# A change to a kernel

A Trainium2 kernel in Tile. Each change is traced through the code before it is run; then its result is given, and at the end why.

## The inputs

From the reference program:

~~~python
D_MODEL = 2048
BATCH = 1
SEQ = 256
DEPTH = 1
DEC_BATCH = 8
DEC_SEQ = 16
PAST_LEN = 128
CHUNK = 64
D_POOL = D_MODEL
POOL_WINDOWS = (2, 4, 8, 16)
N_POOL_GROUPS = len(POOL_WINDOWS)
POOL_GROUP = D_POOL // N_POOL_GROUPS
POOL_KEEP = max(POOL_WINDOWS) - 1
D_INNER = 2 * D_MODEL
SSD_HEAD_DIM = 64
SSD_HEADS = D_INNER // SSD_HEAD_DIM
SSD_GROUPS = 8
HEADS_PER_GROUP = SSD_HEADS // SSD_GROUPS
D_STATE = 128
CONV_W = 4
D_CONV = D_INNER + 2 * SSD_GROUPS * D_STATE
SSD_CHUNK = CHUNK
NORM_GROUP = D_INNER // SSD_GROUPS
D_FF = 4 * D_MODEL
N_BRANCH = 2
OFF_POOL = 0
OFF_Z = OFF_POOL + D_POOL
OFF_XBC = OFF_Z + D_INNER
OFF_DT = OFF_XBC + D_CONV
OFF_GATE = OFF_DT + SSD_HEADS
IN_COLS = OFF_GATE + N_BRANCH * D_MODEL
EPS = 1e-6
kernel_name = 'hybrid_pool_ssd_stream_step'
_drawn_inputs = setup_inputs
def setup_inputs(seed: int = 0) -> dict:
    key = jax.random.key(seed)
    ks = jax.random.split(key, 24)
    f32 = jnp.float32
    nrm = lambda k, shape, s: jax.random.normal(k, shape, f32) * s
    dt0 = jnp.exp(jax.random.uniform(ks[9], (DEPTH, SSD_HEADS), f32, math.log(1e-3), math.log(1e-1)))
    return {
        'x_prompt': nrm(ks[0], (BATCH, SEQ, D_MODEL), 1.0),
        'x_sample': nrm(ks[1], (DEC_BATCH, DEC_SEQ, D_MODEL), 1.0),
        'state_pool': nrm(ks[2], (DEPTH, DEC_BATCH, POOL_KEEP, D_POOL), 1.0),
        'state_conv': nrm(ks[3], (DEPTH, DEC_BATCH, CONV_W - 1, D_CONV), 1.0),
        'state_ssm': nrm(ks[4], (DEPTH, DEC_BATCH, SSD_HEADS, SSD_HEAD_DIM, D_STATE), 0.1),
        'w_in': nrm(ks[5], (DEPTH, D_MODEL, IN_COLS), D_MODEL ** -0.5),
        'pool_w': nrm(ks[6], (DEPTH, N_POOL_GROUPS, POOL_GROUP, POOL_GROUP), POOL_GROUP ** -0.5),
        'pool_scale': 1.0 + nrm(ks[7], (DEPTH, D_POOL), 0.1),
        'conv_w': nrm(ks[8], (DEPTH, CONV_W, D_CONV), CONV_W ** -0.5),
        'conv_b': nrm(ks[10], (DEPTH, D_CONV), 0.01),
        'dt_bias': dt0 + jnp.log(-jnp.expm1(-dt0)),
        'a_log': jnp.log(jax.random.uniform(ks[11], (DEPTH, SSD_HEADS), f32, 1.0, 16.0)),
        'd_skip': 1.0 + nrm(ks[12], (DEPTH, SSD_HEADS), 0.1),
        'ssd_norm': 1.0 + nrm(ks[13], (DEPTH, D_INNER), 0.1),
        'w_pool_proj': nrm(ks[14], (DEPTH, D_POOL, D_MODEL), D_POOL ** -0.5),
        'w_ssd_proj': nrm(ks[15], (DEPTH, D_INNER, D_MODEL), D_INNER ** -0.5),
        'w_out': nrm(ks[16], (DEPTH, D_MODEL, D_MODEL), D_MODEL ** -0.5),
        'g_mix_pre': 1.0 + nrm(ks[17], (DEPTH, D_MODEL), 0.1),
        'g_mix_post': 1.0 + nrm(ks[18], (DEPTH, D_MODEL), 0.1),
        'w_up': nrm(ks[19], (DEPTH, D_MODEL, D_FF), D_MODEL ** -0.5),
        'w_down': nrm(ks[20], (DEPTH, D_FF, D_MODEL), D_FF ** -0.5),
        'g_mlp_pre': 1.0 + nrm(ks[21], (DEPTH, D_MODEL), 0.1),
        'g_mlp_post': 1.0 + nrm(ks[22], (DEPTH, D_MODEL), 0.1),
    }
def setup_inputs(seed=0):
    import zlib
    import numpy as np
    out = dict(_drawn_inputs(seed))
    spreads = {}
    factors = {'conv_b': 3.425}
    for name, (base, spread) in spreads.items():
        noise = np.random.default_rng([zlib.crc32(name.encode()), seed]).standard_normal(out[name].shape)
        drawn = base * np.exp(spread * noise) if base else spread * noise
        out[name] = __import__('jax').numpy.asarray(drawn.astype(out[name].dtype))
    for name, factor in factors.items():
        out[name] = (out[name] * factor).astype(out[name].dtype)
    return out
~~~

## The kernel

This version passes the check below. Parts that the changes do not touch are left out, as marked.

~~~python
from contextlib import ExitStack, contextmanager, nullcontext
import concourse.bass as bass
import concourse.tile as tile
from concourse import mybir
F32 = mybir.dt.float32
F32R = mybir.dt.float32r
I32 = mybir.dt.int32
AF = mybir.ActivationFunctionType
ALU = mybir.AluOpType
PSUM = bass.MemoryType.PSUM
DRAM = bass.MemoryType.DRAM
P = 128
T = 384
TP = 256
NB = 8
TS_ = 16
DM = 2048
KD = DM // P
G = 8
NH = 64
# ... lines 21 to 27 left out
def build(ctx, tc, io):
    nc = tc.nc
    v, s, te, gp, sy = nc.vector, nc.scalar, nc.tensor, nc.gpsimd, nc.sync
    consts = ctx.enter_context(tc.tile_pool(name="consts", bufs=1))
    wpool = ctx.enter_context(tc.tile_pool(name="wpool", bufs=3))
    psm = ctx.enter_context(tc.tile_pool(name="psm", bufs=2, space=PSUM))
    pss = ctx.enter_context(tc.tile_pool(name="pss", bufs=6, space=PSUM))
    dram = ctx.enter_context(tc.tile_pool(name="dram", bufs=1, space=DRAM))
# ... lines 36 to 40 left out
    def mmtile(name):
        return psm.tile([P, 512], F32, tag="mm", name=name)
    def sstile(name):
        return pss.tile([P, 512], F32, tag="ss", name=name)
# ... lines 45 to 53 left out
        h = wpool.tile([P, 1024], F32R, tag="wh", name=f"wh_{name}")
        l = wpool.tile([P, 1024], F32R, tag="wl", name=f"wl_{name}")
# ... lines 56 to 66 left out
    def woven(a):
        return a.rearrange("p (a n) -> p n a", a=2)
    def pairs(a):
        return a.rearrange("p (n a) -> p n a", a=2)
    def even_odd(a):
        return a.rearrange("p (n a) -> p a n", a=2)
    def halves(a):
        return a.rearrange("p (a n) -> p a n", a=2)
# ... lines 75 to 77 left out
        te.matmul(out, wh, xh, start=first, stop=False, **how)
        te.matmul(out, wh, xl, start=False, stop=False, **how)
        return te.matmul(out, wl, xh, start=False, stop=last, **how)
    last = [None]
    bank = [mmtile]
# ... lines 83 to 92 left out
    def take(src, name):
# ... lines 94 to 97 left out
        got, hl = ready.pop(0)
# ... lines 99 to 102 left out
        for todo in steps:
# ... lines 104 to 107 left out
        for q, src in enumerate(units):
# ... lines 109 to 113 left out
    def moving(o, units, lhs, tail, done, pool=None, own=0, hook=None, mid=None, held=None):
        nk = 2 * len(units)
        n = len(units)
        def mm(b, wh, wl, k, k2):
            t = slice(b * P, b * P + P)
            c = slice(k2 * 512, k2 * 512 + 512)
            mh, ml = lhs[k][0][:, t], lhs[k][1][:, t]
            out, vh, vl = pairs(o[b]), woven(wh[:, c]), woven(wl[:, c])
            te.matmul(out, mh, vh, start=k == 0 and b != held, stop=False, skip_group_check=b == held)
            te.matmul(out, mh, vl, start=False, stop=False, skip_group_check=b == held)
            last[0] = te.matmul(out, ml, vh, start=False, stop=k == nk - 1, skip_group_check=b == held)
        for kp in range(n - tail):
            wh, wl = take(*units[kp])
            with behind(last[0] if chain[0] else None):
                for k2 in range(2):
                    for b in range(3):
                        mm(b, wh, wl, kp * 2 + k2, k2)
            if hook and kp in hook:
                hook[kp]()
        w = [wload(*units[kp]) for kp in range(n - tail, n - own)]
        for kp in range(n - own, n):
            f, name = wfetch(*units[kp])
            h = pool.tile([P, 1024], F32R, name=f"eh_{name}")
            l = pool.tile([P, 1024], F32R, name=f"el_{name}")
            s.activation(h, f, AF.Copy)
            v.tensor_tensor(l, f, h.bitcast(F32), ALU.subtract)
            w.append((h, l))
        for b in range(3):
            for i, (wh, wl) in enumerate(w):
                if mid and (b, i) in mid:
                    mid[b, i]()
                with behind(last[0] if mid else None):
                    for k2 in range(2):
                        mm(b, wh, wl, (n - tail + i) * 2 + k2, k2)
            done(b)
# ... lines 149 to 152 left out
        for _ in range(3):
# ... lines 154 to 163 left out
    def norm_bc(pool, sumsq, n, name, after=None, parts=None):
# ... lines 165 to 191 left out
    pa = pha.enter_context(tc.tile_pool(name="pha", bufs=2, reuse_waits="tile"))
# ... lines 193 to 201 left out
    for _ in range(NWARM):
# ... lines 203 to 233 left out
        s.activation(h, x, AF.Copy, scale=g1)
# ... lines 235 to 243 left out
        h = wpool.tile([P, 1024], F32R, tag="wh", name=f"wh_e{k}")[:, : n * 512]
        l = wpool.tile([P, 1024], F32R, tag="wl", name=f"wl_e{k}")[:, : n * 512]
# ... lines 246 to 283 left out
    for k in range(4, KD, 2):
        xsplit(k)
        xsplit(k + 1)
        hl = esplit(k)
# ... lines 288 to 313 left out
    with tc.tile_pool(name="phc", bufs=1, reuse_waits="tile") as pc, tc.tile_pool(name="phc2", bufs=2, reuse_waits="tile") as pc2:
        pst = pc.tile([P, KD, NB, 15], F32, name="pst")
        gp.dma_start(pst, io["state_pool"])
        bufs = []
# ... lines 318 to 321 left out
        A = [
# ... lines 323 to 325 left out
        def pool_tile(gi, k4):
            k = gi * 4 + k4
            ps = early[k] if k < 5 else proj(in_units(1 + k), xg, f"p{k}")
# ... lines 329 to 379 left out
        def pool_map(gi, after=None):
# ... lines 381 to 395 left out
        def gate_a(i):
            ps = proj([io["w_ga"][i, q] for q in range(2)], xg, f"ga{i}")
# ... lines 398 to 401 left out
        def pool_out(i, sg):
            ps = proj([io["w_pp"][i, q] for q in range(2)], A, f"pp{i}")
            v.tensor_tensor(halves(sg), even_odd(ps), halves(sg), ALU.mult)
            gp.dma_start(ma_scr[i], sg)
        def dt_phase(pb):
            ps = mmtile("pj_dt")[:, :T]
            for q in range(2):
                w = wpool.tile([P, 1024], F32, tag="w", name=f"w_dt{q}")
                hl = wpool.tile([P, 8, 2, NH], F32R, tag="wh", name=f"wh_dt{q}")
# ... lines 411 to 421 left out
            raw, ab, e, t1, t2, q = (n64(x) for x in ("raw", "ab", "e", "t1", "t2", "q"))
# ... lines 423 to 465 left out
        def dt_turn(srcs):
            for r in range(2):
                part = srcs[r * 8 : r * 8 + 8]
# ... lines 469 to 480 left out
        for gi in range(4):
            for k4 in range(4):
                rest = pool_tile(gi, k4)
                if gi == 1 and k4 < 2:
                    waiting.append(rest)
                else:
                    rest()
                if gi and k4 == (gi == 1):
                    if gi == 1:
                        bank[0] = sstile
                        sg = []
                        for i in range(4):
                            sg.append(gate_a(i))
                            if waiting:
                                with later():
                                    waiting.pop(0)()
# ... lines 497 to 500 left out
        for nb in range(4):
# ... lines 502 to 507 left out
    def gate_b(i, pool, tag, hook=None):
        ps = proj([io["w_gb"][i, q] for q in range(2)], xg, f"gb{i}", hook)
# ... lines 510 to 513 left out
        gp.dma_start(gb_scr[i], t)
    with tc.tile_pool(name="phd", bufs=2, reuse_waits="tile") as pd, tc.tile_pool(
        name="phd1", bufs=1, reuse_waits="tile"
    ) as pd1:
        cst_ = pd1.tile([P, 48, 9, 3], F32, name="cstate")
        gp.dma_start(cst_, io["state_conv"])
        cbuf = []
        for i in range(3):
            b = pd1.tile([P, 24, 19], F32, name=f"cbuf{i}")
            gp.memset(b[:, 0, :3], 0.0)
            cbuf.append(b)
        seg = lambda a: a.rearrange("p (b t) -> p b t", b=24)
        ncv = [0]
        def conv_in(ui, c, hook=None):
            ps = proj(in_units(ui), xg, f"x{c}", hook)
            b = cbuf[ncv[0] % 3]
            ncv[0] += 1
            with later():
                for a in range(2):
                    c12 = slice(a * 12, a * 12 + 12)
                    v.tensor_tensor(
                        b[:, c12, 3:],
                        even_odd(ps)[:, a].rearrange("p (b t) -> p b t", b=12),
# ... lines 537 to 539 left out
            with later() if ncv[0] <= 6 else behind(silu[0]):
                s.copy(b[:, 16:, :3], cst_[:, c, 1:])
            s.copy(b[:, 1:16, :3], b[:, 0:15, 16:])
            s.copy(cst_[:, c], b[:, 15:, 16:])
            return b
        silu = [None]
        def taps(b, c, tag, nb):
            a = pd.tile([P, T], F32, tag="cacc", name=f"cacc{c}")
            w = lambda j: vec[:, V_CW + c * 4 + j : V_CW + c * 4 + j + 1]
            s.activation(seg(a), b[:, :, 0:16], AF.Copy, scale=w(0))
            for j in range(1, 4):
                v.scalar_tensor_tensor(
                    out=seg(a), in0=b[:, :, j : j + 16], scalar=w(j), in1=seg(a), op0=ALU.mult, op1=ALU.add
# ... lines 553 to 556 left out
        def conv(ui, c, tag, nb, hook=None):
            return taps(conv_in(ui, c, hook), c, tag, nb)
        def doubled(o, src):
            for q in range(2):
                gp.dma_start(o[q::2], src.rearrange("(l t) n -> t l n", l=2))
        tokd = pd.tile([P, 2, NH], F32, name="tokd", bufs=1)
        gp.dma_start(d_scr, tok[:, 8])
        doubled(tokd, d_scr)
        def turned(src, i, o, od):
            xb, scr = [], t_scr[i]
            def turn():
                xb.append(pd.tile([P, T], F32, tag="xb", name=f"xb{i}"))
                v.transpose(xb[0], src)
            def spread():
                for q in range(4):
                    p32 = slice(q * 32, q * 32 + 32)
                    gp.dma_start(
# ... lines 574 to 577 left out
            nb = o.shape[1]
            def fetch():
                gp.dma_start(o[:, 0], scr[:P])
                rows = scr[P : nb * P].rearrange("(b t) n -> t b n", b=nb - 1)
                gp.dma_start(o[:64, 1:], rows[64:])
                gp.dma_start(o[64:, 1:], rows[:64])
                doubled(od, scr[TP:])
            steps.append(wait + [turn, spread, fetch])
# ... lines 586 to 594 left out
        class Pair:
            pass
        def pload(S):
            S.hs = pd.tile([P, NB, 2 * P], F32, tag="hs", name=f"hs{S.nm}")
            gp.dma_start(S.hs, io["ssm"][S.qd])
        def cload(S):
            S.cbcs = []
            for q in range(2):
                cbc = pd.tile([P, 2, T], F32, tag="cbc", name=f"cbc{S.nm}_{q}")
                s.dma_start(cbc, cum_scr[S.h0 + q * 2 : S.h0 + q * 2 + 2, :].partition_broadcast(P))
                S.cbcs.append(cbc)
        def t_cb(D):
            D.cb = sstile(f"cb{D.g}")
            for sb, t0, c0, n in ((0, 0, 0, 256), (1, P, 256, P), (2, TP, T, P)):
                i = te.matmul(
# ... lines 610 to 612 left out
        def t_yi(S):
            S.yi = S.py[:, 256:]
            for c in range(4):
                for r in range(2):
                    i = te.matmul(
# ... lines 618 to 624 left out
        def t_yT(S):
            S.Ys = []
            for q in range(2):
                Y = sstile(f"Y{S.nm}_{q}")
                i = te.transpose(Y[:, TP:T], S.yis[:, q], ident)
                S.Ys.append(Y)
            S.Yb = sstile(f"Yb{S.nm}")
            return i
        lower, upper = slice(0, 64), slice(64, P)
        def t_Y(S):
            for q in range(2):
                Ya, Yb = S.Ys[q], S.Yb[:, q * TP : q * TP + TP]
                for r, sb, e0, n, o, c0 in (
                    (lower, 0, 0, TP, Ya, 0),
                    (upper, 0, 64, 192, Yb, 0),
                    (upper, 1, TP, P, Yb, 64),
                    (lower, 1, TP + 64, 64, Ya, 192),
                    (lower, 2, T + 64, 64, Ya, TP + 64),
                    (upper, 2, T, 64, Yb, 192),
                ):
                    for h in range(2):
                        i = te.matmul(
# ... lines 647 to 651 left out
                            skip_group_check=True,
                        )
            return i
        def t_pp(S, py):
            S.pp = py[:, :256]
            for b in range(2):
                for bl, xl in ((0, 0), (0, 1), (1, 0)):
                    i = te.matmul(
                        pairs(S.pp),
# ... lines 661 to 664 left out
                        skip_group_check=True,
                    )
            return i
        def bside(D):
# ... lines 669 to 671 left out
            with dve_later():
                s.activation(D.Bhl[:, 0], D.Bt, AF.Copy)
                v.tensor_tensor(D.Bhl[:, 1], D.Bt, D.Bhl[:, 0].bitcast(F32), ALU.subtract)
                s.activation(D.Bd[:, 0], D.BD, AF.Copy, scale=sign)
                v.scalar_tensor_tensor(
                    out=D.Bd[:, 1], in0=D.BD, scalar=sign, in1=D.Bd[:, 0].bitcast(F32), op0=ALU.mult, op1=ALU.subtract
                )
        def cside(D):
            D.Cm = pd.tile([P, 2, P], F32, tag="Cm", name=f"Cm{D.g}", bufs=1)
            v.tensor_tensor(
                D.Cm,
                D.CT[:, TP:].unsqueeze(1).to_broadcast([P, 2, P]),
# ... lines 684 to 686 left out
        def mside(D):
            D.cbm = pd.tile([P, 512], F32, tag="cbm", name=f"cbm{D.g}", bufs=1)
            mask = cst[:, C_MASK : C_MASK + 512]
            v.tensor_tensor(D.cbm[:, :TP], D.cb[:, :TP], mask[:, :TP], ALU.mult)
            for lo, hi in ((lower, upper), (upper, lower)):
                v.tensor_tensor(D.cbm[lo, TP:], D.cb[hi, TP:], mask[hi, TP:], ALU.mult)
# ... lines 693 to 700 left out
        def xside(S):
            S.xdt = pd.tile([P, 2, 3, P], F32, tag="xdt", name=f"xdt{S.nm}", bufs=1)
            for q in range(2):
                tv = S.xT[:, q].rearrange("p b (h q) -> p b h q", h=2)
                for o, i, nb in ((S.xdt, 3, 3), (S.xT, 6, 2)):
                    done = v.tensor_tensor(
# ... lines 707 to 712 left out
            with behind(done):
# ... lines 714 to 716 left out
        def hside(S):
            S.xhl = pd.tile([P, 2, 2, 2, P], F32R, tag="xhl", name=f"xhl{S.nm}", bufs=1)
            S.split = s.activation(S.xhl[:, 0], S.xT[:, :, :2], AF.Copy)
            v.tensor_tensor(S.xhl[:, 1], S.xT[:, :, :2], S.xhl[:, 0].bitcast(F32), ALU.subtract)
            S.xd = pd.tile([P, 2, 2, P], F32R, tag="xd", name=f"xd{S.nm}", bufs=1)
            with behind(S.split):
                s.activation(S.xd, S.xD, AF.Copy)
            v.scalar_tensor_tensor(
# ... lines 725 to 729 left out
                op1=ALU.subtract,
            )
        def eside(S, q):
            if q == 0:
                S.E = pd.tile([P, 4, 512], F32, tag="E", name=f"E{S.nm}", bufs=1)
            for hh in (q * 2, q * 2 + 1):
                ch = S.cbcs[q][:, hh % 2]
                for row, t0, e0 in ((0, 0, 0), (9, P, P), (1, P, TP), (2, TP, T)):
                    s.activation(
                        S.E[:, hh, e0 : e0 + P],
                        ch[:, t0 : t0 + P],
                        AF.Relu,
                        bias=tok[:, row, S.h0 + hh : S.h0 + hh + 1],
                        scale=-1.0,
                    )
        def expside(S):
            s.activation(S.E, S.E, AF.Exp, scale=-1.0)
# ... lines 747 to 755 left out
        def state(S):
            def t_su():
                su = [sstile(f"su{S.nm}_{q}") for q in range(4)]
                for l in range(2):
                    for part in range(2):
                        for q in range(4):
                            t = slice(q * 32, q * 32 + 32)
                            i = te.matmul(
                                pairs(su[q][:, l * 256 : l * 256 + 256]),
                                S.D.Bd[t, part, l],
                                S.xd[t, l].rearrange("p j n -> p n j"),
                                start=part == 0,
                                stop=part == 1,
                            )
                for q in range(4):
                    hr = S.hs[:, q::4].rearrange("p h (a n) -> p h a n", a=2)
                    v.tensor_tensor(hr, hr, su[q].rearrange("p (h n a) -> p h a n", h=2, a=2), ALU.add)
                return i
            lump(t_su)
            gp.dma_start(io["new_ssm_s"][S.qd], S.hs)
        def final(S):
            D, g = S.D, S.g
            pe = pd.tile([P, 2, P], F32, tag="pe", name=f"pe{S.nm}", bufs=1)
            s.copy(pe, even_odd(S.pp))
            s.dma_start(io["new_ssm_p"][S.qd], pe.rearrange("p j n -> p (j n)"))
            if S.jp == 0:
                D.ssum = pd.tile([P, T], F32, tag="ssum", name=f"ssum{g}", bufs=1)
            for q, j in enumerate(S.js):
                x, z = D.xs[j], D.zs[j]
                i = v.scalar_tensor_tensor(
# ... lines 786 to 790 left out
                    op1=ALU.add,
                )
                if q == 0:
                    S.taken = i
                xm = x[:, 64 : 64 + TP]
                v.tensor_tensor(xm, xm, S.Yb[:, q * TP : q * TP + TP], ALU.add)
                v.tensor_tensor(z, z, x, ALU.mult)
                if j == 0:
                    s.activation(D.ssum, z, AF.Square)
                else:
                    qs = pd.tile([P, T], F32, tag="ysq", name=f"ysq{g}_{j}")
                    s.activation(qs, z, AF.Square)
                    gp.tensor_tensor(D.ssum, D.ssum, qs, ALU.add)
        def finish(D):
            D.bc = norm_bc(pd, D.ssum, 512, f"g{D.g}", last[0], D.parts)
        def store(D):
            bc = D.bc
            for j in range(4):
# ... lines 809 to 813 left out
                gp.dma_start(a_scr[i], z)
        def pair(D, jp):
            S = Pair()
            S.D, S.g, S.jp, S.js = D, D.g, jp, (jp * 2, jp * 2 + 1)
            S.nm, S.qd = f"{D.g}_{jp}", D.g * 2 + jp
# ... lines 819 to 821 left out
        for g in range(G):
            cs = [g * 4, 32 + g, g * 4 + 1, 40 + g, g * 4 + 2, g * 4 + 3]
            names = [f"x{c}" for c in cs] + [f"z{g}_{j}" for j in range(4)]
            queue.extend((in_units(17 + g * 10 + i)[q], f"{nm}_{q}") for i, nm in enumerate(names) for q in range(2))
        queue.extend((io["w_gb"][i, q], f"gb{i}_{q}") for i in range(KD) for q in range(2))
        queue.extend((io["w_ssd"][i, q], f"sp{i}_{q}") for i in range(KD) for q in range(4))
        queue.extend((io["w_out"][nb, kp], f"wo{nb}_{kp}") for nb in range(4) for kp in range(8 if nb < 3 else 3))
        prev = None
        for g in range(G + 1):
            if g == G:
# ... lines 832 to 842 left out
                def between():
                    with later():
                        for fn in work.pop(0):
# ... lines 846 to 848 left out
                py = mmtile("pp_last")
# ... lines 850 to 853 left out
                final(prev.p[1])
# ... lines 855 to 866 left out
            def first():
                D.xs.append(taps(b0, g * 4, "xs", 6))
            seen = []
            def first_behind():
                seen.append(1)
                if len(seen) == 2:
                    with later():
                        first()
                    xturned(D, g, 0)
            if g:
                first()
# ... lines 878 to 889 left out
            D.xs.append(conv(u0 + 2, g * 4 + 1, "xs", 6))
# ... lines 891 to 896 left out
            D.done = silu[0]
# ... lines 898 to 902 left out
            S.py = mmtile(f"py{S.nm}")
# ... lines 904 to 912 left out
            if g:
                state(prev.p[1])
                final(prev.p[1])
            D.xs.append(taps(b2, g * 4 + 2, "xs", 6))
# ... lines 917 to 920 left out
            D.xs.append(conv(u0 + 5, g * 4 + 3, "xs", 6))
            xturned(D, g, 3)
            with nullcontext() if g else behind(D.done):
                eside(S, 0)
            def zproj(j):
                ps = proj(in_units(u0 + 6 + j), xg, f"z{g}_{j}")
                z = pd.tile([P, T], F32, tag="zs", name=f"zs{g}_{j}", bufs=8)
                with later():
                    v.tensor_tensor(halves(z), even_odd(ps), halves(rstd), ALU.mult)
                    s.activation(z, z, AF.Silu)
                D.zs.append(z)
# ... lines 932 to 935 left out
            with nullcontext() if g else behind(S.split):
# ... lines 937 to 939 left out
            with nullcontext() if g else behind(S.split):
# ... lines 941 to 951 left out
            S1.py = mmtile(f"py{S1.nm}")
# ... lines 953 to 958 left out
            final(S)
            if g:
                with behind(S.taken):
                    store(prev)
            prev = D
        gp.dma_start(io["new_conv"], cst_)
    ms_ = []
    mpool = ExitStack()
    with ExitStack() as phe:
        pe1 = phe.enter_context(tc.tile_pool(name="phe", bufs=1, reuse_waits="tile"))
        pe2 = phe.enter_context(tc.tile_pool(name="phe2", bufs=4, reuse_waits="tile"))
        pe4 = phe.enter_context(tc.tile_pool(name="phe4", bufs=2, reuse_waits="tile"))
        ab = []
        def aload():
            for i in (len(ab), len(ab) + 1):
                a = pe2.tile([P, T], F32, tag="ar", name=f"ar{i}")
                sy.dma_start(a, a_scr[i])
                h = pe1.tile([P, T], F32R, name=f"abh{i}")
                l = pe1.tile([P, T], F32R, name=f"abl{i}")
                with later():
                    s.activation(h, a, AF.Copy)
                    v.tensor_tensor(l, a, h.bitcast(F32), ALU.subtract)
                ab.append((h, l))
        for i in range(8, KD):
            gate_b(i, pe4, "gbt", aload)
        chain[0] = False
        main.close()
        mp = mpool.enter_context(tc.tile_pool(name="mp", bufs=1, side="right", reuse_waits="tile"))
        for i in range(KD):
            ma, gb = (mp.tile([P, T], F32, tag=f"{n}r", name=f"{n}r{i}", bufs=2) for n in ("ma", "gb"))
            gp.dma_start(ma, ma_scr[i])
            gp.dma_start(gb, gb_scr[i])
            ps = proj([io["w_ssd"][i, q] for q in range(4)], ab, f"sp{i}")
            h = mp.tile([P, T], F32R, name=f"mh{i}")
            l = mp.tile([P, T], F32R, name=f"ml{i}")
            v.tensor_tensor(halves(gb), even_odd(ps), halves(gb), ALU.mult)
            v.tensor_tensor(ma, ma, gb, ALU.add)
            s.activation(h, ma, AF.Copy)
# ... lines 997 to 1004 stand in the diff
        v.tensor_tensor(pre, st[:, b, 0:1], st[:, b, 1:2], ALU.add)
        v.tensor_tensor(pre, pre, st[:, b, 2:3], ALU.add)
        v.tensor_scalar(pre, pre, 1.0 / DM, EPS, ALU.mult, ALU.add)
        root[0] = s.activation(rt, st[:, b, 3:4], AF.Sqrt, bias=pre, scale=1.0 / DM)
        v.tensor_scalar(ms, st[:, b, 3:4], 1.0 / DM, pre, ALU.mult, ALU.add)
        v.reciprocal(y, rt)
        v.tensor_scalar(ms, ms, y, y, ALU.mult, ALU.mult)
        if doubled:
            root[1] = v.scalar_tensor_tensor(out=y, in0=ms, scalar=3.0, in1=y, op0=ALU.subtract, op1=ALU.mult)
            return y
        v.tensor_scalar(ms, ms, -0.5, 1.5, ALU.mult, ALU.add)
        v.tensor_tensor(y, y, ms, ALU.mult)
        return y
    blk = lambda i: slice(i * 512, i * 512 + 512)
# ... lines 1019 to 1025 stand in the diff
            k = len(xs2)
            xs2.append((pool.tile([P, T], F32R, name=f"x1h{k}"), pool.tile([P, T], F32R, name=f"x1l{k}")))
    xtiles(pg0, NE)
    with tc.tile_pool(name="phf", bufs=1, side="right", reuse_waits="tile") as pf, tc.tile_pool(
        name="phf2", bufs=2, side="right", reuse_waits="tile"
    ) as pf2:
        hm = pf.tile([P, 3, DM], F32, name="hm")
        st = pf.tile([P, 3, 4], F32, name="st1")
        st2 = pf.tile([P, 3, 4], F32, name="st2")
        phk = ExitStack()
        pk = phk.enter_context(tc.tile_pool(name="phk", bufs=1, reuse_waits="tile"))
        ys = [None] * 3
        ca, cd = [None], [None]
        def act(fn):
            with behind(ca[0]):
                ca[0] = fn()
        def dve(fn):
            with behind(cd[0]):
                cd[0] = fn()
        def residual(b, i):
            xb = x1[:, b, blk(i)]
            dve(
                lambda: v.scalar_tensor_tensor(
                    out=xb, in0=hm[:, b, blk(i)], scalar=ys[b], in1=xb, op0=ALU.mult, op1=ALU.add
                )
            )
        def square(b, i):
            q = pf2.tile([P, 512], F32, tag="q", name=f"q2_{b}_{i}", bufs=1)
            act(lambda: s.activation(q, x1[:, b, blk(i)], AF.Square, accum_out=st2[:, b, i : i + 1]))
        A, L = [], []
        def turn(o, blocks, ks):
            with behind(last[0]):
                j = 0
                for k in ks:
                    for b in blocks:
                        i = te.transpose(o[:, j * P : j * P + P], x1[:, b, k * P : k * P + P], ident)
                        j += 1
            last[0] = i
        def early_turn():
            j = len(A)
            A.append(sstile(f"trm{j}"))
            turn(A[j], (0, 1), (2 * j, 2 * j + 1))
        def late_turn():
            i = len(L)
            L.append(sstile(f"trl{i}"))
            turn(L[i], (2,), range(4 * i, 4 * i + 4))
        def part(k, late):
            i = k % 4 if late else k % 2
            o = L[k // 4] if late else A[k // 2]
            t = slice(P, 192) if late else slice(0, P)
            n = P if late else TP
            g1 = vec[:, V_GMLP + k : V_GMLP + k + 1]
            h, l = (halves(a)[:, :, t] for a in xs2[k])
            return halves(o[:, i * n : i * n + n]), h, l, g1
        def hi(ks, late):
            for k in ks:
                src, h, l, g1 = part(k, late)
                act(lambda: s.activation(h, src, AF.Copy, scale=g1))
        def lo(ks, late):
            for k in ks:
                src, h, l, g1 = part(k, late)
                dve(
                    lambda: v.scalar_tensor_tensor(
                        out=l, in0=src, scalar=g1, in1=h.bitcast(F32), op0=ALU.mult, op1=ALU.subtract
# ... lines 1090 to 1096 left out
        for nb in range(4):
            gpo = pf2.tile([P, 512], F32, tag="gpo", name=f"gpo{nb}", bufs=1)
            sy.dma_start(gpo, io["g_mix_post"][blk(nb)].partition_broadcast(P))
            s.activation(gpo, gpo, AF.Copy, scale=-0.5)
            o = [sstile(f"wo{nb}_{b}") for b in range(3)]
            def scaled(b, nb, o, gpo):
                return v.tensor_tensor(hm[:, b, blk(nb)], o[b], gpo, ALU.mult)
            def done(b):
                q = pf2.tile([P, 512], F32, tag="q", name=f"q1_{nb}_{b}", bufs=1)
                sq = lambda: s.activation(q, o[b], AF.Square, accum_out=st[:, b, nb : nb + 1])
                if nb < 3:
                    sq()
                    scaled(b, nb, o, gpo)
                    return
                act(sq)
                with behind(ca[0]), behind(cd[0]):
                    ys[b] = postnorm(pf2, st, b, "n1", doubled=True)
                ca[0], cd[0] = root[0], root[1]
                if b == 2:
                    return
                for i in range(3):
                    residual(b, i)
                dve(lambda: scaled(b, nb, o, gpo))
                residual(b, 3)
                if b == 1:
                    square(0, 0)
                    square(0, 1)
            moving(
                o,
                [(io["w_out"][nb, kp], f"wo{nb}_{kp}") for kp in range(8)],
                ms_,
                5 if nb == 3 else 0,
                done,
                pk,
                5 if nb == 3 else 0,
                None,
# ... lines 1133 to 1139 stand in the diff
        chain[0] = True
        front, back = slice(0, P), slice(P, 192)
        def weft(a, t):
            return halves(a)[:, :, t].rearrange("p a n -> p n a")
        def prod(ns, ks, t=slice(0, 192)):
            with behind(last[0]):
                for k in ks:
                    for n in ns:
                        w = uw[n + k // 8 * 2]
                        c = slice(k % 8 * P, k % 8 * P + P)
                        ins = mm3(
                            pairs(ups[n])[:, t],
                            w[0][:, c],
                            w[1][:, c],
                            weft(xs2[k][0], t),
                            weft(xs2[k][1], t),
                            k == 0,
                            k == KD - 1,
                            skip_group_check=True,
                        )
            last[0] = ins
        def prod_back(ns, ks):
            with behind(last[0]):
                for xl in (0, 1):
                    for k in ks:
                        for n in ns:
                            w = uw[n + k // 8 * 2]
                            c = slice(k % 8 * P, k % 8 * P + P)
                            for half in (0, 1) if xl == 0 else (0,):
                                ins = te.matmul(
                                    pairs(ups[n])[:, back],
# ... lines 1171 to 1174 left out
                                    skip_group_check=True,
                                )
            last[0] = ins
        def chained(src, name):
            w, _ = wfetch(src, name)
            h = wpool.tile([P, 1024], F32R, tag="wh", name=f"wh_{name}")
            l = wpool.tile([P, 1024], F32R, tag="wl", name=f"wl_{name}")
            act(lambda: s.activation(h, w, AF.Copy))
            dve(lambda: v.tensor_tensor(l, w, h.bitcast(F32), ALU.subtract))
            return h, l
        for _ in range(3):
# ... lines 1186 to 1189 left out
        dve(lambda: scaled(2, 3, o, gpo))
# ... lines 1191 to 1207 left out
        late_turn()
        hi((10, 11), False)
        hi(range(8, 12), True)
        square(1, 1)
        lo((8, 9, 10, 11), False)
        lo(range(8, 12), True)
        prod((0, 1), (4, 5))
        early_turn()
        late_turn()
        hi(range(12, 16), False)
        hi(range(12, 16), True)
        lo(range(12, 16), False)
        lo(range(12, 16), True)
        prod((0, 1), (6, 7))
        prod((0,), range(8, 16))
        uw.append(chained(io["w_up"][1, 1], "up1_1"))
        prod((1,), range(8, KD))
# ... lines 1225 to 1230 stand in the diff
        with behind(cd[0]):
            for b in range(3):
                y = postnorm(pf2, st2, b, "n2")
                v.tensor_scalar(dgh[:, b, :], ident, y, None, ALU.mult)
                v.scalar_tensor_tensor(
                    out=dgl[:, b, :], in0=ident, scalar=y, in1=dgh[:, b, :].bitcast(F32), op0=ALU.mult, op1=ALU.subtract
                )
        ups.append(sstile("pj_up2")[:, :T])
        uw = {2: u20, 4: wload(io["w_up"][2, 1], "up2_1")}
        prod((2,), range(12))
        bc = sstile("bc2")[:, :T]
        with behind(last[0]):
            te.matmul(pairs(bc), onesr, woven(dgh.rearrange("p b t -> p (b t)")), start=True, stop=False)
# ... lines 1244 to 1320 stand in the diff
    c[:, C_IDENT : C_IDENT + P] = np.eye(P)
    c[:, C_ONES : C_ONES + P] = 1.0
    tri = i[:, None] <= i[None, :]
    same = (i[:, None] // TS_) == (i[None, :] // TS_)
    c[:, C_MASK : C_MASK + P] = tri
    c[:, C_MASK + P : C_MASK + 2 * P] = 1.0
    c[:, C_MASK + 2 * P : C_MASK + 3 * P] = tri
    c[:, C_MASK + 3 * P : C_MASK + 4 * P] = tri & same
    even = (i // TS_) % 2 == 0
    c[:, C_CM : C_CM + P] = even
    c[:, C_CM + P : C_CM + 2 * P] = ~even
    for b in range(NB):
        c[b * TS_ : b * TS_ + TS_, C_BM + b] = 1.0
    for g, w in enumerate(WINDOWS):
        c[:, C_RC + g * 16 : C_RC + g * 16 + 16] = 1.0 / np.minimum(w, np.arange(16) + 1)
    m = np.ones(T, np.float32)
    m[0] = m[P] = 0.0
    m[TP::TS_] = 0.0
    c[:, C_SCAN : C_SCAN + T] = m
    return c
def _tiles(np, w, cols):
    kt = w.shape[0] // P
    return np.stack([w[:, c : c + P].reshape(kt // 8, 8, P, P).transpose(0, 2, 1, 3).reshape(kt // 8, P, 1024) for c in cols])
def _moving(np, w):
    r, c = w.shape
# ... lines 1346 to 1348 left out
def kernel(**inputs):
# ... lines 1350 to 1359 left out
    xcat = np.concatenate([a["x_prompt"].reshape(TP, DM), a["x_sample"].reshape(P, DM)])
# ... lines 1361 to 1373 left out
    d = {
# ... lines 1375 to 1379 left out
        "x_tok": xcat.reshape(3, P, DM),
# ... lines 1381 to 1384 left out
        "w_ga": _tiles(np, w_in, range(12352, 12352 + DM, P)),
        "w_gb": _tiles(np, w_in, range(12352 + DM, 12352 + 2 * DM, P)),
        "w_pp": _tiles(np, a["w_pool_proj"][0], range(0, DM, P)),
        "w_ssd": _tiles(np, a["w_ssd_proj"][0], range(0, DM, P)),
        "w_out": _moving(np, a["w_out"][0]),
        "w_up": _tiles(np, a["w_up"][0], range(0, 4 * DM, P)),
        "w_down": np.ascontiguousarray(
            _moving(np, a["w_down"][0]).reshape(4, 8, 4, P, 1024).transpose(1, 0, 2, 3, 4)
# ... lines 1393 to 1401 left out
        "g_mlp_post": a["g_mlp_post"][0],
    }
    outs = {
        "y": (3, P, DM),
# ... lines 1406 to 1411 left out
    io = {k: nc.dram_tensor(k, x.shape, F32, kind="ExternalInput").ap() for k, x in d.items()}
    for k, shp in outs.items():
        io[k] = nc.dram_tensor(k, shp, F32, kind="ExternalOutput").ap()
    with tile.TileContext(nc) as tc, ExitStack() as ctx:
        build(ctx, tc, io)
    r = run_bass_kernel_spmd(nc, [d], core_ids=[0]).results[0]
    y = r["y"].reshape(T, DM)
    npool = r["new_pool"].transpose(2, 3, 0, 1).reshape(9, 15, DM)
# ... lines 1420 to 1422 left out
    return (
        c(y[:TP].reshape(1, TP, DM)),
        c(y[TP:].reshape(NB, TS_, DM)),
        c(npool[:1].reshape(1, 1, 15, DM)),
        c(nconv[:1].reshape(1, 1, 3, 6144)),
        c(r["new_ssm_p"].reshape(16, P, 4, 64).transpose(0, 2, 3, 1)).reshape(1, 1, NH, 64, P),
        c(npool[1:].reshape(1, NB, 15, DM)),
# ... lines 1430 to 1432 left out
~~~

## The check

Each version is built for the chip and then run in the instruction-level simulator with its race detector on. The run must end, and the outputs must be finite and agree with the reference within bounds. A version can fail by a data race, a semaphore race, a deadlock, NaN or inf, wrong values, a read of memory that it has not written, or a refusal by the build. The simulator fills memory that was never written with NaN and refuses most reads of bytes that still belong to an earlier tile. Tile gives a tile its slot at its first write; tiles of one tag take their slots in the order in which the code first writes them, while other ready work may be reordered; a deadlock over slots is found when the kernel is built.

## Change 1, to the kernel above

~~~diff
--- before.py
+++ after.py
@@ -997,8 +997,11 @@
             v.tensor_tensor(l, ma, h.bitcast(F32), ALU.subtract)
             ms_.append((h, l))
     res = ctx.enter_context(tc.tile_pool(name="res", bufs=1, reuse_waits="tile"))
-    x1 = res.tile([P, 3, DM], F32, name="x1")
     r2 = res.tile([P, T], F32, name="r2")
+    xpool = ExitStack()
+    xp = xpool.enter_context(tc.tile_pool(name="xp", bufs=1, side="right", reuse_waits="tile"))
+    x1 = xp.tile([P, 3, DM], F32, name="x1")
+    x1_scr = [dram.tile([P, DM], F32, name=f"x1_scr{b}") for b in range(3)]
     root = [None, None]
     def postnorm(pool, st, b, name, doubled=False):
         pre, ms, rt, y = (pool.tile([P, 1], F32, tag=f"n{i}", name=f"n{i}_{name}{b}", bufs=3) for i in range(4))
@@ -1019,7 +1022,8 @@
     for b in range(3):
         sy.dma_start(x1[:, b, :], io["x_tok"][b])
     NE = 4
-    pg0 = ctx.enter_context(tc.tile_pool(name="pg0", bufs=1, reuse_waits="tile"))
+    upool = ExitStack()
+    pg0 = upool.enter_context(tc.tile_pool(name="pg0", bufs=1, reuse_waits="tile"))
     xs2 = []
     def xtiles(pool, n):
         for _ in range(n):
@@ -1133,7 +1137,7 @@
                 {(2, 3): first_turns} if nb == 3 else None,
             )
         phk.close()
-        pga = ctx.enter_context(tc.tile_pool(name="pga", bufs=1, reuse_waits="tile"))
+        pga = upool.enter_context(tc.tile_pool(name="pga", bufs=1, reuse_waits="tile"))
         xtiles(pga, KD - NE)
         ups = [mmtile(f"pj_up{n}")[:, :T] for n in range(2)]
         uw = [wload(io["w_up"][n, q], f"up{n}_{q}") for n, q in ((0, 0), (1, 0), (0, 1))]
@@ -1225,6 +1229,8 @@
         chain[0] = False
         for b, i in ((1, 2), (1, 3), (2, 0), (2, 1), (2, 2), (2, 3)):
             square(b, i)
+        for b in range(3):
+            gp.dma_start(x1_scr[b], x1[:, b, :])
         u20 = chained(io["w_up"][2, 0], "up2_0")
         dgh = pf.tile([P, 3, P], F32R, name="dgh2")
         dgl = pf.tile([P, 3, P], F32R, name="dgl2")
@@ -1244,77 +1250,200 @@
             last[0] = te.matmul(pairs(bc), onesr, woven(dgl.rearrange("p b t -> p (b t)")), start=False, stop=True)
         prod((2,), range(12, KD))
         s.copy(halves(r2), even_odd(bc))
+    xpool.close()
     mpool.close()
-    with tc.tile_pool(name="phg", bufs=1, reuse_waits="tile") as pg, tc.tile_pool(
-        name="phg2", bufs=2, reuse_waits="tile"
+    with tc.tile_pool(name="phg", bufs=1, side="right", reuse_waits="tile") as pg, tc.tile_pool(
+        name="phg2", bufs=2, side="right", reuse_waits="tile"
     ) as pg2:
-        hacc = pg.tile([P, 3, DM], F32, name="hacc")
-        gpo = pg.tile([P, DM], F32, name="gpo2")
-        gp.dma_start(gpo, io["g_mlp_post"].partition_broadcast(P))
-        s.activation(gpo, gpo, AF.Copy, scale=-0.5)
-        st3 = pg.tile([P, 3, 4], F32, name="st3")
-        pg.tile([P, 112], F32, name="pad_e")
         NC = 8
+        HALVES = (("b22", "V", "U", "W"), ("b21", "X", "b11"))
+        USES = {
+            "b11": ((0, 0), (7, 2)),
+            "b21": ((1, 3), (7, 5)),
+            "b22": ((2, 8), (8, 9)),
+            "X": ((3, 4),),
+            "U": ((4, 6),),
+            "W": ((5, 7),),
+            "V": ((6, 1), (8, 2)),
+        }
+        SEEDED = (0, 1, 3, 4, 5)
+        LEFT = {(0, 0): 1, (0, 1): 2, (1, 0): 3, (1, 1): 6, (2, 0): 7, (2, 1): 8}
+        first = {m: f for fs in reversed(HALVES) for f in reversed(fs) for m, _ in USES[f]}
+        final = {m: f for fs in HALVES for f in fs for m, _ in USES[f]}
+        FH, FL = [None] * 2, [None] * 2
+        V2 = [None] * 2
+        def ff_tile(f8, ps, plain):
+            g, q, p = f8 // 4, f8 % 4 // 2, f8 % 2
+            if f8 % 4 == 0:
+                FL[g] = pg2.tile([P, 2, 10, P], F32R, tag=f"fl{g}", name=f"fl{g}", bufs=1)
+                FH[g] = pg2.tile([P, 2, 10, P], F32R, tag=f"fh{g}", name=f"fh{g}", bufs=1)
+            if q == 0:
+                V2[p] = pg2.tile([P, 10, P], F32, tag="ff", name=f"ff{g}{p}", bufs=2)
+            t = V2[p][:, q * 3 : q * 3 + 3, :].rearrange("p s t -> p (s t)")
+            for c, w in ((slice(0, TP), slice(0, P)), (slice(TP, T), slice(P, 192))):
+                v.scalar_tensor_tensor(
+                    out=halves(t[:, c]), in0=even_odd(ps)[:, :, w], scalar=0.0, in1=halves(r2[:, c]), op0=ALU.max, op1=ALU.mult
+                )
+            s.activation(t, t, AF.Square)
+            if plain:
+                h, l = (a[g][:, p, q * 3 : q * 3 + 3, :].rearrange("p s t -> p (s t)") for a in (FH, FL))
+                s.activation(h, t, AF.Copy)
+                v.tensor_tensor(l, t, h.bitcast(F32), ALU.subtract)
+            elif q:
+                x = V2[p]
+                for o, a, b in ((6, 1, 4), (7, 0, 6), (8, 3, 7), (9, 5, 2), (1, 1, 0)):
+                    v.tensor_tensor(x[:, o], x[:, a], x[:, b], ALU.subtract)
+                s.activation(FH[g][:, p], x, AF.Copy)
+                v.tensor_tensor(FL[g][:, p], x, FH[g][:, p].bitcast(F32), ALU.subtract)
+        acc = pg.tile([P, 18, 512], F32, name="acc")
+        hacc = lambda b, nb: acc[:, nb // 2 * 9 + LEFT[b, nb % 2], :]
+        nraw = [0]
+        def raw(name):
+            nraw[0] += 1
+            if nraw[0] % 3 == 0:
+                return wpool.tile([P, 1024], F32, tag="w", name=f"w_{name}")
+            return pg.tile([P, 1024], F32, tag="wd", name=f"w_{name}", bufs=6)
+        def split(w, name):
+            h = wpool.tile([P, 1024], F32R, tag="wh", name=f"wh_{name}")
+            l = wpool.tile([P, 1024], F32R, tag="wl", name=f"wl_{name}")
+            s.activation(h, w, AF.Copy)
+            v.tensor_tensor(l, w, h.bitcast(F32), ALU.subtract)
+            return h, l
+        def down_pair(c8, np_):
+            bank, kept = {}, {}
+            src = lambda i, j, g: io["w_down"][c8, np_ * 2 + j - 1, g * 2 + i - 1]
+            def load(f, g, i, j):
+                w = raw(f"{f}{c8}_{np_}{g}")
+                sy.dma_start(w, src(i, j, g))
+                return w
+            def add(o, a, b):
+                v.tensor_tensor(o, a, b, ALU.add)
+                return o
+            def form(f, g):
+                k = lambda n: kept[n, g]
+                if f in ("b11", "b21", "b22"):
+                    return load(f, g, int(f[1]), int(f[2]))
+                if f in ("U", "V"):
+                    w = load(f, g, 1, 2)
+                    gp.dma_start(w, src(*((1, 1) if f == "U" else (2, 2)), g), accum_op=ALU.add)
+                    return w
+                if f == "W":
+                    return add(k("U"), k("U"), k("b22"))
+                return add(k("b21"), k("b21"), k("W"))
+            def taken(m):
+                o, dst = bank[m], acc[:, np_ * 9 + m, :]
+                if c8 == 0 or m in SEEDED:
+                    s.copy(dst, o)
+                else:
+                    v.tensor_tensor(dst, o, dst, ALU.add)
+            for part in HALVES:
+                for g in range(2):
+                    for f in part:
+                        w = kept[f, g] = form(f, g)
+                        wh, wl = split(w, f"{f}{c8}_{np_}{g}")
+                        for m, slot in USES[f]:
+                            if m not in bank:
+                                bank[m] = (mmtile if m > 6 else sstile)(f"wd{c8}_{np_}_{m}")
+                                if c8 and m in SEEDED:
+                                    s.copy(bank[m], acc[:, np_ * 9 + m, :])
+                            held = c8 > 0 and m in SEEDED
+                            for k2 in range(2):
+                                c = slice(k2 * 512, k2 * 512 + 512)
+                                mh, ml = FH[g][:, k2, slot, :], FL[g][:, k2, slot, :]
+                                out, vh, vl = pairs(bank[m]), woven(wh[:, c]), woven(wl[:, c])
+                                begin = g + k2 == 0 and first[m] == f
+                                end = g == 1 and k2 == 1 and final[m] == f
+                                te.matmul(out, mh, vh, start=begin and not held, stop=False, skip_group_check=held)
+                                te.matmul(out, mh, vl, start=False, stop=False, skip_group_check=held)
+                                te.matmul(out, ml, vh, start=False, stop=end, skip_group_check=held)
+                            if g and final[m] == f:
+                                taken(m)
+        def converted():
+            q = lambda m: acc[:, m::9, :]
+            return [
+                lambda o=o, a=a, b=b, op=op: v.tensor_tensor(q(o), q(a), q(b), op)
+                for o, a, b, op in (
+                    (1, 1, 0, ALU.add),
+                    (0, 5, 0, ALU.subtract),
+                    (3, 3, 6, ALU.subtract),
+                    (3, 3, 0, ALU.subtract),
+                    (4, 4, 0, ALU.add),
+                    (2, 2, 4, ALU.add),
+                    (6, 6, 4, ALU.add),
+                )
+            ]
+        todo = []
         for c8 in range(NC):
-            hh = []
+            plain = c8 == NC - 1
+            if plain:
+                todo = converted()
             for f8 in range(8):
                 f = c8 * 8 + f8
                 ps = ups[f] if f < 3 else proj([io["w_up"][f, 0], io["w_up"][f, 1]], xs2, f"up{f}")
-                t = pg2.tile([P, T], F32, tag="t", name=f"ht{f}")
-                for c, w in ((slice(0, TP), slice(0, P)), (slice(TP, T), slice(P, 192))):
-                    v.scalar_tensor_tensor(
-                        out=halves(t[:, c]), in0=even_odd(ps)[:, :, w], scalar=0.0, in1=halves(r2[:, c]), op0=ALU.max, op1=ALU.mult
-                    )
-                s.activation(t, t, AF.Square)
-                h = pg2.tile([P, T], F32R, tag=f"hh{f8}", name=f"hh{f}", bufs=1)
-                l = pg2.tile([P, T], F32R, tag=f"hl{f8}", name=f"hl{f}", bufs=1)
-                s.activation(h, t, AF.Copy)
-                v.tensor_tensor(l, t, h.bitcast(F32), ALU.subtract)
-                hh.append((h, l))
-            for nb in range(4):
-                o = [sstile(f"wd{c8}_{nb}_{b}") for b in range(3)]
-                end = c8 == NC - 1 and nb == 3
-                held = 2 if end else None
-                if end:
-                    s.copy(o[held], hacc[:, held, blk(nb)])
-                def done(b):
-                    dst = hacc[:, b, blk(nb)]
-                    if c8 == 0:
-                        s.copy(dst, o[b])
-                        return
-                    if b == held:
-                        dst = o[b]
-                    else:
-                        v.tensor_tensor(dst, o[b], dst, ALU.add)
-                    if c8 < NC - 1:
-                        return
-                    q = pg2.tile([P, 512], F32, tag="q3", name=f"q3_{nb}_{b}")
-                    s.activation(q, dst, AF.Square, accum_out=st3[:, b, nb : nb + 1])
-                    if nb < 3:
-                        v.tensor_tensor(dst, dst, gpo[:, blk(nb)], ALU.mult)
-                        return
-                    if b == 0:
-                        pg.tile([P, 128], F32, name="pad_z")
-                    z3 = pg.tile([P, 512], F32, name=f"z3_{b}")
-                    v.tensor_tensor(z3, dst, gpo[:, blk(nb)], ALU.mult)
-                    y = postnorm(pg2, st3, b, "n3", doubled=True)
-                    for i in range(4):
-                        z = z3 if i == 3 else hacc[:, b, blk(i)]
-                        for n, c in enumerate((slice(0, 256), slice(256, 512)) if b + i == 5 else (slice(0, 512),)):
-                            v.scalar_tensor_tensor(
-                                out=z[:, c], in0=z[:, c], scalar=y, in1=x1[:, b, blk(i)][:, c], op0=ALU.mult, op1=ALU.add
-                            )
-                            (s if n else sy).dma_start(io["y"][b][:, blk(i)][:, c], z[:, c])
-                moving(
-                    o,
-                    [(io["w_down"][c8, nb, kp], f"wd{c8}_{nb}_{kp}") for kp in range(4)],
-                    hh,
-                    4 if end else 0,
-                    done,
-                    pg,
-                    2 if end else 0,
-                    held=held,
-                )
+                ff_tile(f8, ps, plain)
+                if todo:
+                    todo.pop(0)()
+            if not plain:
+                for np_ in range(2):
+                    down_pair(c8, np_)
+        upool.close()
+        pz = ctx.enter_context(tc.tile_pool(name="pz", bufs=1, reuse_waits="tile"))
+        x1 = pz.tile([P, 3, DM], F32, name="x1b")
+        gpo = pz.tile([P, DM], F32, name="gpo2")
+        gp.dma_start(gpo, io["g_mlp_post"].partition_broadcast(P))
+        for b in range(3):
+            gp.dma_start(x1[:, b, :], x1_scr[b])
+        s.activation(gpo, gpo, AF.Copy, scale=-0.5)
+        st3 = pz.tile([P, P], F32, name="st3")[:, :12].rearrange("p (b n) -> p b n", b=3)
+        hh = []
+        for f8 in range(8):
+            g, q, p = f8 // 4, f8 % 4 // 2, f8 % 2
+            flat = lambda a: a[:, p, q * 3 : q * 3 + 3, :].rearrange("p s t -> p (s t)")
+            hh.append((flat(FH[g]), flat(FL[g])))
+        c8 = NC - 1
+        class Own:
+            @staticmethod
+            def tile(shape, dtype, name):
+                if name.startswith("eh"):
+                    return pg2.tile(shape, dtype, tag="ff", name=name, bufs=2)
+                return pz.tile(shape, dtype, name=name)
+        for nb in range(4):
+            o = [sstile(f"wd{c8}_{nb}_{b}") for b in range(3)]
+            end = nb == 3
+            held = 2 if end else None
+            if end:
+                s.copy(o[held], hacc(held, nb))
+            def done(b):
+                dst = hacc(b, nb)
+                if b == held:
+                    dst = o[b]
+                else:
+                    v.tensor_tensor(dst, o[b], dst, ALU.add)
+                q = pz.tile([P, 512], F32, tag="q3", name=f"q3_{nb}_{b}", bufs=2)
+                s.activation(q, dst, AF.Square, accum_out=st3[:, b, nb : nb + 1])
+                if nb < 3:
+                    v.tensor_tensor(dst, dst, gpo[:, blk(nb)], ALU.mult)
+                    return
+                z3 = pz.tile([P, 512], F32, name=f"z3_{b}")
+                v.tensor_tensor(z3, dst, gpo[:, blk(nb)], ALU.mult)
+                y = postnorm(pz, st3, b, "n3", doubled=True)
+                for i in range(4):
+                    z = z3 if i == 3 else hacc(b, i)
+                    for n, c in enumerate((slice(0, 256), slice(256, 512)) if b + i == 5 else (slice(0, 512),)):
+                        v.scalar_tensor_tensor(
+                            out=z[:, c], in0=z[:, c], scalar=y, in1=x1[:, b, blk(i)][:, c], op0=ALU.mult, op1=ALU.add
+                        )
+                        (s if n else sy).dma_start(io["y"][b][:, blk(i)][:, c], z[:, c])
+            moving(
+                o,
+                [(io["w_down"][c8, nb, kp], f"wd{c8}_{nb}_{kp}") for kp in range(4)],
+                hh,
+                4 if end else 0,
+                done,
+                Own,
+                2 if end else 0,
+                held=held,
+            )
 def _consts(np):
     c = np.zeros((P, C_END), np.float32)
     i = np.arange(P)
~~~

### Trace

1. Hunks in order.
 - `x1` moves from `res` (left) to a new right-side pool `xp` above `mp`; DRAM tiles `x1_scr0..2` appear.
 - `pg0` and `pga` move into `upool`.
 - `x1` is stored to `x1_scr` on the gpsimd queue.
 - `xpool.close()` comes before `mpool.close()`; `phg` and `phg2` go right.
 - The down projection of chunks 0 to 6 becomes nine products per column pair: `acc` [P,18,512], tags `wd`(6), `w`, `ff`(2), `fh0/1`, `fl0/1`, seven `ss` and two `mm` banks per pair. Seven vector operations convert `acc`.
 - Chunk 7 stays plain through `moving`, with the new pool `pz` and class `Own`.

2. Block meaning. `f8 = g*4 + q*2 + p`, and `t` is `V2[p][:, q*3:q*3+3]`. Slots 0,1,2 hold token blocks 0,1,2 with q=0, and slots 3,4,5 hold them with q=1. The weight unit `g*2+i-1` holds K tiles `g*4+(i-1)*2+k2`, so i-1=q and k2=p. The matmul reads `FH[g][:, k2, slot, :]`, which is the matching K tile.

3. Left operands. With a11=s0, a21=s1, a12=s3, a22=s4: s6=a21-a22; s7=a11-a21+a22; s8=a12-a11+a21-a22; s9=s5-s2; finally s1=a21-a11. Is s1 overwritten too early? `(6,1,4)` reads it first and `(1,1,0)` is last. All ten slots are written before `s.activation(FH[g][:, p], x, AF.Copy)`.

4. Right operands. U=b12+b11 and V=b12+b22 by the accumulating DMA; W=U+b22; X=b21+W. W overwrites U's tile after U's split, and X overwrites b21's tile after b21's split. `kept["W", g]` is U's tile and still holds W when X reads it in the second half.

5. Products: m0=a11·b11, m1=a12·b21, m2=s8·b22, m3=a22·X, m4=s6·U, m5=s7·W, m6=(a21-a11)·V. m7=s2·b11+s5·b21 is output (2,0). m8=(s5-s2)·b22+s2·(b12+b22)=s5·b22+s2·b12 is output (2,1).

6. Conversion by hand.
 - q1=m0+m1 is C11.
 - q0=m5-m0, q4=m4+m5-m0=a11b12+a11b22-a21b22+a22b22.
 - q2=m2+q4=a11b12+a12b22, which is C12.
 - q6=m6+q4=a21b12+a22b22, which is C22.
 - q3=m3-m6-m5+m0: the b12 and b22 terms cancel, leaving a21b11+a22b21, which is C21.
 - q3 reads q6 before q6 is changed. `LEFT` names 1,2,3,6,7,8, which agree. `acc[:, m::9, :]` is rows m and m+9, the two pairs. Seven operations are popped in f8=0..6, before `moving`.

7. Matmul flags. `first`: m8 to b22, m7 to b21, m2 to b22. `final`: m8 to V, m7 to b11, m2 to b22. m8 on chunk 0 starts at b22, g=0, k2=0; V at g=0 does not start; it ends at V, g=1, k2=1, then `taken(8)`. Every unseeded bank gets exactly one start. On chunk 0 `taken` copies all 9 rows for each `np_`, so `acc` has no unwritten row before it is read.

8. Seeding. `s.copy(bank[m], acc[...])` followed by matmuls with start=False. Are the written bits set in the seeded bank? The Trainium skill (PSUM) says ScalarE writes neither set nor clear the bits, and that a matmul without `first_mm` overwrites where a bit is clear. A seed therefore needs a bank in which matmuls have set the bits on all 512 columns since its last start. Seeded m are 0,1,3,4,5, all from `sstile`. Unseeded m7 and m8 are in `mmtile`, where 384-column projections sit. Chunk 0 writes 14 full-width `ss` tiles over six banks, after `pj_up2` and `bc2`, whose outputs stop at column 384. Rotation through all six covers every bank. m2 and m6 in later chunks start full-width too.

9. That leaves two dependencies. The bank that `proj` uses here is `bank[0]`, set to `sstile` near the pool phase, and the lines after that are left out. Were it still `sstile`, columns 384 to 511 would lose their seeds. The printed lines do not show it. The choice of slot from the free pool is likewise unseen; with 14 tiles against 6 slots a cold bank is unlikely. Neither makes a demonstrated fault.

10. PSUM slots. `ss` order in a pair is m2,m6,m4,m5,m1,m3,m0. The seventh, m0, needs m2's bank, which `taken(2)` frees at b22, g=1, code that precedes m1. The `mm` order is m8 then m7, two slots; m8 is taken at V, g=1. No product waits on a later tile of its tag.

11. Raw weight slots. Ten `raw` calls per pair: b22,V,U (g0), b22,V,U (g1), b21,b11 (g0), b21,b11 (g1). First pair: calls 3,6,9 are `w`: U g0, U g1, b21 g1, with three slots. U g0 is released by X g0, before call 9. In the second pair calls 12,15,18 are V g0, V g1, b11 g0, all short lived. At most two U tiles are pinned across the half, so `wd` with six slots always drains. `wh` and `wl` are released by matmuls that need no later split.

12. Accumulating DMA. `sy.dma_start(w, ...)` then `gp.dma_start(w, ..., accum_op=ALU.add)`. The Trainium skill (DMA) allows accumulation only from GpSimd, and requires the earlier DMA's semaphore to be waited for. Both write the same tile `w`, so the tile tracking puts that wait between them; F32 to F32 needs no cast. The splits read `w` after it.

13. `V2` and FH lifetimes. Tag `ff`: V2[0] and V2[1] are live over f8 0..3; f8=4 takes the first slot after its split. FH[g] of chunk c+1 waits for chunk c's matmuls, all earlier in the code. In the plain chunk only slots 0..5 of FH and FL are written, and `hh` reads `q*3 : q*3+3`, exactly those. `Own` puts two `eh` tiles (4096 B) into `ff` (5120 B), two slots, after V2's last readers.

14. `x1` through DRAM. Store comes after squares of every block of x1[2], whose residuals precede them. The reload reads `x1_scr[b]`, a tracked tile, and the new `x1` is written before `done` reads it at nb=3. Rebinding `x1`, `first`, `final`, `gpo` affects closures only after their last call; `bank` in `down_pair` is local and `proj` keeps the outer one.

15. Pool order. Right: mp, xp, phf, phf2; closed phf2, phf, xp, mp. Left: res, pg0, phk closed, pga; `upool.close()` pops pga, pg0, then pz opens. Last in, first out on each side.

16. Space, C = constants. Chunks 0 to 6: wpool 36864, r2 1536, xs2 49152, acc 36864, wd 24576, FH and FL 40960, ff 10240: C+200192. The old last phase was wpool 36864, res 26112, xs2 49152, phg 56304, phg2 31792: C+200224, so this fits. With pz: x1 24576, gpo 8192, st3 512, q3 4096, z3 6144, el 8192, small 48, sum 51760; 36864+1536+51760+112640 = C+202800. That exceeds the old last phase by 2576. Is there an older, larger point? The w_out phase has wpool 36864, r2 1536, pg0 12288, phk 40960 on the left; mp 55296, x1 24576, hm 24576, st 96, dgh2 and dgl2 3072, gpo and q 4096, small 48 on the right: C+203408, the same bytes before the change. If pools reserve their full extent, as `pad_e` tuning suggests, C+202800 fits; a thin margin, with C unseen.

17. Numerics. Three-pass splitting is kept on the combined operands; sums of up to four blocks enlarge rounding by a small factor, and the result is normalised. The bound is not printed.

18. Weighing. Algebra, flags, slot order and lifetimes all close. The riskiest access is the seeded `s.copy(bank[m], acc[...])` with start=False, closed by m7 and m8 being kept off `SEEDED` and by chunk 0's full-width starts. Residual risk lies in the unseen `bank[0]`, the pz space and the bound. The forecast is a pass.

Verdict before the run: it passes the check (chance of passing: 77 in 100).

### Result

The version passed the check.

## Why change 1 passed

A near version was refused by the build:

~~~text
ValueError: Not enough space for pool "pz" with 58.875 kb per partition, max_allocated=0 in MemoryType.SB. There was 52.46875 kb per partition left
  Pool allocated at kernel.py:1390
  line 1542, in kernel: with tile.TileContext(nc) as tc, ExitStack() as ctx:
~~~

From that version to this one:

~~~diff
--- before.py
+++ after.py
@@ -1405,4 +1405,6 @@
             @staticmethod
             def tile(shape, dtype, name):
+                if name.startswith("eh"):
+                    return pg2.tile(shape, dtype, tag="ff", name=name, bufs=2)
                 return pz.tile(shape, dtype, name=name)
         for nb in range(4):
~~~

The place that decided is the left-side pool `pz`. The near version was refused there: it needed 58.875 kB (60288 B) and 52.46875 kB (53728 B) was left, so it was short by 6560 B. `moving` is called with `own` 2 on the last block, so `pool.tile` makes two `eh` tiles of 4096 B. The differing line `return pg2.tile(shape, dtype, tag="ff", name=name, bufs=2)` moves those 8192 B out of `pz`, leaving 52096 B, which fits with 1632 B to spare.

`phg2` does not grow. An `ff` slot is sized by `V2`, [P, 10, P] in F32, 5120 B, and there are two slots for two `eh` tiles. The last readers of `V2` are the splits in `ff_tile`, which the code issues before the final `moving`, so Tile can order the reuse.

The deciding rule is the build's space limit, from the message; the sizes come from the code.

The seeded products are the other risk. The PSUM page says ScalarE writes leave the written bits alone, so a seed survives only on columns whose bits matmuls have set since the bank's last start, as a full-width start does for the whole bank. Chunk 0 makes full-width starts in every `ss` tile of its pairs. Whether later projections stay out of those banks rests on unprinted lines; the pass makes that likely.

On a chip. No chip run of this version is shown, and a pass in the simulator leaves that open.

The trace in hindsight. The forecast was right. Steps 3 to 7 closed the algebra and the flags; steps 8 and 16 carried the two open risks, seeding and space.

Step 16 is false in "small 48, sum 51760": four tags with three buffers are twelve tiles, each padded to 32 B, so 384 B and 52096 B, the near message's 60288 less 8192. Its "C+202800" becomes C+203136. Its "st 96" is 128 B padded, so "C+203408" becomes C+203776. The old last phase has the same slips, so "C+200224" becomes C+200576 and the excess is 2560 B, not 2576. The message puts the limit at C+204768, so the conclusion stands.

Steps 8 and 9 rested on the unseen `bank[0]` and slot choice, and step 16 guessed at the limit. The result settles the space doubt and the unprinted numerical bound, and makes the seeding likely sound in the simulator.

To carry over. When a change opens a new pool beside live ones, add its tiles in bytes with each small tile padded to 32 B per partition. For a tile lent to another pool's tag, check slot size, slot count and the last reader of the old tiles.
